# A change to a kernel

A Trainium2 kernel in raw Bass. Each change is traced through the code before it is run; then its result is given, and at the end why.

## The inputs

From the reference program:

~~~python
D_MODEL = 1024
BATCH = 1
SEQ = 1024
DEPTH = 1
CHUNK = 64
Q_BLOCK = 128
MLA_HEADS = 8
QK_NOPE_DIM = 64
QK_ROPE_DIM = 32
QK_HEAD_DIM = QK_NOPE_DIM + QK_ROPE_DIM
V_HEAD_DIM = 64
Q_LORA_RANK = 256
KV_LORA_RANK = 128
ROPE_THETA = 10000.0
CONV_WIDTH = D_MODEL // 2
CONV_KERNEL = 31
N_BRANCHES = 2
N_GROUPS = 4
EXPERTS_PER_GROUP = 8
N_EXPERTS = N_GROUPS * EXPERTS_PER_GROUP
TOP_K_IN_GROUP = 2
EXPERT_FF = 256
EPS = 1e-6
IN_SIZES = (Q_LORA_RANK, KV_LORA_RANK, QK_ROPE_DIM, 2 * CONV_WIDTH, N_BRANCHES * D_MODEL)
IN_COLS = sum(IN_SIZES)
IN_SPLITS = tuple(int(v) for v in np.cumsum(IN_SIZES)[:-1])
kernel_name = "hybrid_mla_conformer_hiermoe_block"
~~~

The reference program's inputs, by name, type and shape:

~~~text
x: float32 [1, 1024, 1024]
positions: int32 [1, 1024]
g_mix: float32 [1, 1024]
w_in: float32 [1, 1024, 3488]
g_q_lora: float32 [1, 256]
w_uq: float32 [1, 256, 768]
g_kv_lora: float32 [1, 128]
w_ukv: float32 [1, 128, 1024]
g_qk_q: float32 [1, 96]
g_qk_k: float32 [1, 96]
w_o_mla: float32 [1, 512, 1024]
w_dw: float32 [1, 31, 512]
b_dw: float32 [1, 512]
g_conv_ln: float32 [1, 512]
b_conv_ln: float32 [1, 512]
w_conv_out: float32 [1, 512, 1024]
b_gates: float32 [1, 2048]
w_out: float32 [1, 1024, 1024]
g_ffn: float32 [1, 1024]
w_group_router: float32 [1, 1024, 4]
b_group_router: float32 [1, 4]
w_expert_router: float32 [1, 1024, 32]
b_expert_router: float32 [1, 32]
w_e_gate: float32 [1, 32, 1024, 256]
w_e_up: float32 [1, 32, 1024, 256]
w_e_down: float32 [1, 32, 256, 1024]
~~~

## The kernel

This version passes the check below. Parts that the changes do not touch are left out, as marked.

~~~python
import concourse.bass as bass
from concourse import mybir
from contextlib import ExitStack
F32 = mybir.dt.float32
F32R = mybir.dt.float32r
BF16 = mybir.dt.bfloat16
I32 = mybir.dt.int32
U32 = mybir.dt.uint32
ALU = mybir.AluOpType
ACT = mybir.ActivationFunctionType
AX = mybir.AxisListType
P = 128
D = 1024
T = 1024
NTILE = T // P
KD = D // P
HEADS, NOPE, ROPE, VD = 8, 64, 32, 64
QK = NOPE + ROPE
HALF = ROPE // 2
QL, KVL = 256, 128
DOWN = QL + KVL + ROPE
CW = 512
NC = CW // P
TAPS = 31
PAD = TAPS - 1
NG, EPG, FF = 4, 8, 256
NE = NG * EPG
EPS = 1e-6
CHUNK = 64
MASKED = -1e30
THETA = 10000.0
OVB = 2 * T // P
MAXB = OVB + NE
SLOTS = 4
DSLOTS = 3
NBT = MAXB + SLOTS
NTAB = 64
GLU_UNITS = 2 * NC
GATE_UNITS = 2 * D // P
IN_UNITS = GLU_UNITS + GATE_UNITS
OUT_UNITS = D // P
TAPS_PER_UNIT = 7
LO_SPLIT = 5
LN_UNIT = 20
def build(nc, x, positions, g_mix, w_in, g_q_lora, w_uq, g_kv_lora, w_ukv, g_qk_q, g_qk_k,
# ... lines 46 to 48 left out
    K = 1024
    base = (nc.sbuf_base + 127) // 128 * 128
    at = {"top": base}
    def place(name, shape, dt, offset):
        return nc.alloc_sbuf_tensor_at(name, shape, dt, offset=offset)
    def room(nbytes):
        o = at["top"]
        at["top"] += (nbytes + 31) // 32 * 32
        assert at["top"] <= nc.sbuf_usable_end, at["top"]
        return o
    def small(name, shape, dt=F32):
        n = 2 if dt == BF16 else 4
        for s in shape[1:]:
            n *= s
        return place(name, shape, dt, room(n))
# ... lines 64 to 78 left out
    UW = T + PAD
    up = [place(f"up{c}", [P, UW], F32, o) for c, o in enumerate((R3 + 16 * K, R3 + 20 * K + 256, R2 + 48 * K, R2 + 56 * K))]
    sg = place("sg", [P, T], F32, R3 + 25 * K)
    QTO = room(8 * K)
# ... lines 83 to 117 left out
    ONO = room(2 * K)
    On = place("On", [P, HEADS * VD], F32, ONO)
    QDO = room(NTILE * DOWN * 4)
# ... lines 121 to 126 left out
    wout_hi = [place(f"wout_hi{k}", [P, D], F32R, o) for k, o in enumerate(
        (R6 + 8 * K, R6 + 16 * K, R6 + 12 * K, R6 + 20 * K, QTO, QTO + 4 * K, QDO, QDO + 4 * K))]
    ident = small("ident", [P, P])
    mean_w = small("mean_w", [P, P])
    mrow = small("mrow", [1, 2, P], BF16)
    before = small("before", [P, P], BF16)
# ... lines 133 to 135 left out
    V_GM, V_BG, V_BD, V_GL, V_BL, V_GQ, V_GK, V_NQ, V_NK = 0, 8, 24, 28, 32, 36, 38, 39, 40
    NV = 41
# ... lines 138 to 212 left out
    h2_d = nc.dram_tensor("h2_rows", (T, D), F32, kind="Internal").ap()
    first_d = nc.dram_tensor("first", (2, P), F32, kind="Internal").ap()
    pb = nc.alloc_psum_tensor("pb", [P, 8, 512], F32)
    def banks(a, n):
        return pb[:, a:a + n, :].rearrange("p b f -> p (b f)")
    ctx = ExitStack()
    with ctx:
        ctx.enter_context(nc.allow_non_contiguous_dma(reason="small per-channel vectors"))
        def sem(name):
            return ctx.enter_context(nc.semaphore(name))
# ... lines 223 to 249 left out
        x1_ps, x1_ok, ss7, rs7, h2_ok, h2t_ps, h2t_ok, lg_ps, lg_ok = [sem(n) for n in
            ("x1_ps", "x1_ok", "ss7", "rs7", "h2_ok", "h2T_ps", "h2T_ok", "logits_ps", "logits_ok")]
# ... lines 252 to 271 left out
        VALUE_COL, GATE_COL, LOGIT_COL = DOWN, DOWN + CW, DOWN + 2 * CW
        PREP = ["qdT", "q0", "q1", "kv0", "kv1", "qT0", "kT0", "qT1", "kT1"]
        GU_BANK = (2, 6)
        WOUT_ORDER = (4, 5, 6, 0, 1, 2, 7, 3)
        EARLY = ((NTILE - 1) * HEADS + 4, (NTILE - 1) * HEADS + 5)
        def slots(j, h, part):
            got = [("oT", j - 1)] if (h, part) == (2, 1) and j else []
            nxt = {(0, 0): "qdT", (0, 1): "q0", (1, 0): "q1", (1, 1): "kv0", (2, 0): "kv1", (4, 1): "qT0", (5, 1): "kT0", (6, 1): "qT1", (7, 1): "kT1"}
            return got + ([(nxt[h, part], j + 1)] if j + 1 < NTILE and (h, part) in nxt else [])
# ... lines 281 to 286 left out
        SMALL_VECS = ((V_GM, g_mix, 8), (V_BG, b_gates, 16), (V_BD, b_dw, 4), (V_GL, g_conv_ln, 4),
# ... lines 288 to 308 left out
            def load_unit(b, col):
                sp.dma_start(ws_raw[:, b, :, :], win_v[:, :, bass.ds(col, P)]).then_inc(ws_in[b], 16)
# ... lines 311 to 346 left out
            def load_gu(e):
                b = e % SLOTS
                sp.dma_start(wgu_raw[:, b, 0, :, :].rearrange("p (o i) f -> p o (i f)", i=2), w_e_gate[0, e].rearrange(pair, p=P, i=2)).then_inc(w_in0[b], 16)
                sp.dma_start(wgu_raw[:, b, 1, :, :].rearrange("p (o i) f -> p o (i f)", i=2), w_e_up[0, e].rearrange(pair, p=P, i=2)).then_inc(w_in0[b], 16)
            def load_down(e):
                b = e % DSLOTS
                sp.dma_start(wed_raw[:, b, :, :], w_e_down[0, e].rearrange("(k p) f -> p k f", p=P)).then_inc(w_in1[b], 16)
            def confirm_gu(e):
                sp.wait_ge(w_in0[e % SLOTS], 32 * (e // SLOTS + 1))
                sp.sem_inc(gu_here, 1)
            def confirm_down(e):
                sp.wait_ge(w_in1[e % DSLOTS], 16 * (e // DSLOTS + 1))
                sp.sem_inc(down_here, 1)
# ... lines 360 to 392 left out
        def _(pool):
            g = nc.gpsimd
            n = [0]
            def link(ins):
                n[0] += 1
                ins.then_inc(pch, 1)
                pool.wait_ge(pch, n[0])
            link(g.memset(ident[:, :], 0.0))
            g.affine_select(out=ident[:, :], in_=ident[:, :], compare_op=ALU.not_equal, fill=1.0, base=0,
                            pattern=[[-1, P]], channel_multiplier=1).then_inc(ident_ok, 1)
            g.memset(mean_w[:, :], 1.0 / CW)
# ... lines 404 to 417 left out
            g.memset(mrow[:, 1, CHUNK:P], MASKED)
            g.iota(trow[:, :], pattern=[[P, NTILE]], base=-T, channel_multiplier=1, allow_small_or_imprecise_dtypes=True)
            g.iota(home[:, :], pattern=[[P, NE]], base=0, channel_multiplier=0, allow_small_or_imprecise_dtypes=True)
            g.iota(down4[:, :], pattern=[[-1, NG]], base=NG, channel_multiplier=0, allow_small_or_imprecise_dtypes=True)
            g.iota(down32[:, :], pattern=[[-1, NE]], base=NE, channel_multiplier=0, allow_small_or_imprecise_dtypes=True)
            g.iota(io7[:, :], pattern=[[P, 7]], base=P, channel_multiplier=0, allow_small_or_imprecise_dtypes=True)
            g.iota(up32[:, :], pattern=[[1, NE]], base=1, channel_multiplier=0, allow_small_or_imprecise_dtypes=True)
            g.iota(pcol[:, :], pattern=[[1, 1]], base=0, channel_multiplier=1, allow_small_or_imprecise_dtypes=True)
            g.iota(io4[:, :], pattern=[[SLOTS, MAXB // SLOTS]], base=0, channel_multiplier=0, allow_small_or_imprecise_dtypes=True).then_inc(consts, 1)
            def rstd(dst, src, count, power):
                link(g.tensor_scalar(dst, src, 1.0 / count, EPS, ALU.mult, ALU.add))
                return g.tensor_tensor(dst, dst, power, ALU.pow)
            for j in range(NTILE):
# ... lines 431 to 455 left out
            for j in range(NTILE):
                pool.wait_ge(ss7, j + 1)
                rstd(rs1[:, j:j + 1], ss1[:, j:j + 1], D, mhalf[:, 0, 0:1]).then_inc(rs7, 1)
            g.iota(iop[:, :], pattern=[[1, P]], base=0, channel_multiplier=0, allow_small_or_imprecise_dtypes=True)
            g.iota(iob[:, :], pattern=[[1, NBT]], base=0, channel_multiplier=0, allow_small_or_imprecise_dtypes=True).then_inc(iota_ok, 1)
            pool.wait_ge(a_ok, NTILE)
            for b in range(2):
                g.memset(hg[b][:, :], 0.0).then_inc(hg_zero, 1)
            for b in range(2):
                pool.dma_start(first_d[b:b + 1, :].rearrange("a p -> p a"), ident[:, 0:1]).then_inc(y_out[b], 16)
            for i in range(2):
                pool.wait_ge(h2_out[i], 16 * NTILE // 2)
            def gather(b, count, made):
                if made is not None:
                    pool.wait_ge(hgt_ps, made)
                    g.tensor_tensor(icol[b][:, :], stok[:, bass.ds(count - 1, 1)], zero_i[:, :], ALU.add).then_inc(ic_ok, 1)
                pool.wait_ge(ic_ok, count)
                pool.sem_inc(pch, 1)
                g.indirect_dma_start(out=hg[b][:, :], out_offset=None, in_=h2_d,
                                     in_offset=bass.IndirectOffsetOnAxis(ap=icol[b][:, 0:1].bitcast(U32), axis=0),
                                     bounds_check=T - 1, oob_is_err=False).then_inc(hg_in[b], 16)
            def scatter(b, count, before):
                g.tensor_tensor(rcol[b][:, :], stok[:, bass.ds(count - 1, 1)], zero_i[:, :], ALU.add).then_inc(rc_ok, 1)
                pool.wait_ge(rc_ok, count)
                pool.wait_ge(y_a, count + 1)
                pool.sem_inc(pch, 1)
                pool.wait_ge(y_out[1 - b], before)
                pool.sem_inc(pch, 1)
                g.indirect_dma_start(out=out[0], out_offset=bass.IndirectOffsetOnAxis(ap=rcol[b][:, 0:1].bitcast(U32), axis=0),
                                     in_=yb[b][:, :], in_offset=None, compute_op=ALU.add,
                                     bounds_check=T - 1, oob_is_err=False).then_inc(y_out[b], 16)
# ... lines 487 to 502 left out
        def _(act):
# ... lines 504 to 506 left out
            def sumsq(j):
                act.wait_ge(x_in[j], 16)
                if j:
                    act.wait_ge(s_ss, j)
                a.activation(sqj[:, :], xs[:, j, :], ACT.Square, accum_out=ss1[:, j:j + 1]).then_inc(s_ss, 1)
            def down_out(j):
                act.wait_ge(dn_ps, j + 1)
                a.activation(qd[:, j, :], pb[:, 6 + j % 2, 0:DOWN], ACT.Copy).then_inc(dn_ev, 1)
                act.wait_ge(dn_ev, j + 1)
                if j:
                    act.wait_ge(ss3_ok, j)
                for s, (lo, hi) in enumerate(((0, QL), (QL, QL + KVL), (QL + KVL, DOWN))):
                    i = a.activation(sq3[:, lo:hi], qd[:, j, lo:hi], ACT.Square, accum_out=ss3[:, s, j:j + 1])
                i.then_inc(ss3_ok, 1)
# ... lines 521 to 533 left out
            def unit_hi(u):
                act.wait_ge(ws_in[u % 2], 16 * (u // 2 + 1) if u < IN_UNITS else 16 * (IN_UNITS // 2) + 32 * ((u - IN_UNITS) // 2 + 1))
                if u >= 2:
                    act.wait_ge(u_mm, u - 1)
                a.activation(ws[0][:, u % 2, :, :], ws_raw[:, u % 2, :, :], ACT.Copy).then_inc(u_hi, 1)
            def misc(kind, t):
                s = at_stage[kind, t]
                M = pb[:, 7, :]
# ... lines 542 to 605 left out
            def exps(n):
                j, h = divmod(n, HEADS)
                w = (j + 1) * P
                act.wait_ge(mx_ok, n + 1)
                if n >= 2:
                    act.wait_ge(pt_ok, n - 1)
                a.activation(pr[:, n % 2, 0:w], banks(2 * (n % 2), 2)[:, 0:w], ACT.Exp,
                             bias=nmax[:, n % 2:n % 2 + 1], accum_out=rsum[:, j % 2, h:h + 1]).then_inc(ex_ok, 1)
# ... lines 614 to 641 left out
            def wout_half(k):
                if k in (0, 2):
                    act.wait_ge(u_mm, IN_UNITS + OUT_UNITS - 1 + k // 2)
                a.activation(wout_hi[k][:, :], wout[:, k, :], ACT.Copy).then_inc(wo_hi_ok, 1)
# ... lines 646 to 659 left out
            def half_two(j):
                act.wait_ge(h2t_ps, j + 1)
                if j >= 2:
                    act.wait_ge(lg_ps, j - 1)
                a.activation(h2T[:, j % 2, :, :], banks(4, 2).rearrange("p (k t) -> p k t", k=KD), ACT.Copy).then_inc(h2t_ok, 1)
# ... lines 665 to 675 left out
            def table(col):
                return btab_i[0:1, bass.ds(col, 1)]
            def expert_of(n, i):
                return act.value_load(table(i * SLOTS + n), min_val=1, max_val=NE)
            def expert_hi(q, h, e):
                ks = slice(h * (KD // 2), (h + 1) * (KD // 2))
                raw = wgu_raw[:, 0, :, ks, :] if e is None else wgu_raw[:, bass.ds((e + (SLOTS - 1)) % SLOTS, 1), :, ks, :].rearrange("p o g k f -> p (o g) k f")
                if e is not None and h == 0:
                    act.wait_ge(gu_here, e)
                a.activation(wgu_hi[q % 2][:, :, ks, :], raw, ACT.Copy).then_inc(gu_hi, 1)
            def down_hi(q, i, e):
                act.wait_ge(down_here, e)
                act.wait_ge(y_ps, i * SLOTS + (q + 1))
                for h in range(2):
                    a.activation(wed_hi[:, h, :], wed_raw[:, bass.ds((e + (DSLOTS - 1)) % DSLOTS, 1), h, :].rearrange("p o f -> p (o f)"), ACT.Copy).then_inc(dn2_hi, 1)
            def silu(q, i):
                nth = i * SLOTS + (q + 1)
                act.wait_ge(gu_ps, nth)
                a.activation(sil[:, :], pb[:, GU_BANK[q % 2], 0:FF], ACT.Silu).then_inc(sil_ok, 1)
            def gathered_hi(q, count):
                act.wait_ge(hgt_ps, count)
                a.activation(hgT[q % 2][0][:, :, :], banks(0, 2).rearrange("p (k t) -> p k t", k=KD), ACT.Copy).then_inc(hgt_hi, 1)
            act.wait_ge(x1_out, 16 * NTILE)
# ... lines 699 to 740 left out
        def _(dve):
            v = nc.vector
            n = [0]
            def link(ins):
                n[0] += 1
                ins.then_inc(dch, 1)
                dve.wait_ge(dch, n[0])
            def row_scale(j):
                dve.wait_ge(s_rs, j + 1)
                v.tensor_scalar(xs[:, j, :], xs[:, j, :], rs1[:, j:j + 1], None, ALU.mult).then_inc(s_xn, 1)
# ... lines 751 to 762 left out
            def lo_half(j):
                dve.wait_ge(s_hi, j + 1)
                v.tensor_tensor(hT[1][:, :, j * P:(j + 1) * P], hp[:, j % 2, :, :],
                                hT[0][:, :, j * P:(j + 1) * P].bitcast(F32), ALU.subtract).then_inc(s_lo, 1)
# ... lines 767 to 779 left out
            def unit_lo(u):
                dve.wait_ge(u_hi, u + 1)
                if u >= 2:
                    dve.wait_ge(u_mm, u - 1)
                v.tensor_tensor(ws[1][:, u % 2, :, :], ws_raw[:, u % 2, :, :], ws[0][:, u % 2, :, :].bitcast(F32), ALU.subtract).then_inc(u_lo, 1)
            def tap(k):
                c, t = divmod(k, TAPS)
                w = dwc[:, t * NC + c:t * NC + c + 1]
                src = up[c][:, t:t + T]
                if t == 0:
                    link(v.tensor_scalar(cv[:, c, :], src, w, vcol[:, V_BD + c:V_BD + c + 1], ALU.mult, ALU.add))
                else:
                    i = v.scalar_tensor_tensor(out=cv[:, c, :], in0=src, scalar=w, in1=cv[:, c, :], op0=ALU.mult, op1=ALU.add)
                    if t < TAPS - 1:
                        link(i)
                    else:
                        i.then_inc(conv_done, 1)
            def rotary_angles():
# ... lines 798 to 801 left out
                TWO_PI = 6.283185307179586
# ... lines 803 to 810 left out
                PI = 3.1415925
# ... lines 812 to 819 left out
                def gain(w, half):
                    return gqk[:, w, NOPE + half * HALF:NOPE + (half + 1) * HALF].unsqueeze(1).broadcast_to([P, NTILE, HALF])
# ... lines 822 to 832 left out
            def misc(kind, t):
                s = at_stage[kind, t]
                M = pb[:, 7, :]
# ... lines 836 to 891 left out
            def rowmax(n):
                j, h = divmod(n, HEADS)
                dve.wait_ge(sc_ok, n + 1)
                if n >= 2:
                    dve.wait_ge(ex_ok, n - 1)
                v.tensor_reduce(out=nmax[:, n % 2:n % 2 + 1], in_=banks(2 * (n % 2), 2)[:, 0:(j + 1) * P],
                                axis=AX.X, op=ALU.max, negate=True).then_inc(mx_ok, 1)
            def conv_lo(c):
                dve.wait_ge(sp_hi, c + 1)
                v.tensor_tensor(aT[1][:, 4 + 2 * c:6 + 2 * c, :], cv[:, 2 * c:2 * c + 2, :], aT[0][:, 4 + 2 * c:6 + 2 * c, :].bitcast(F32), ALU.subtract).then_inc(sp_lo, 1)
# ... lines 902 to 930 left out
            for c in range(2):
                dve.wait_ge(sp_hi, c + 3)
                v.tensor_tensor(aT[1][:, 2 * c:2 * c + 2, :], attnT[:, 2 * c:2 * c + 2, :], aT[0][:, 2 * c:2 * c + 2, :].bitcast(F32), ALU.subtract).then_inc(sp_lo, 1)
            def wout_rest(k, count):
                dve.wait_ge(wo_hi_ok, count)
                v.tensor_tensor(wout_lo[:, k, :], wout[:, k, :], wout_hi[k][:, :].bitcast(F32), ALU.subtract).then_inc(wo_lo_ok, 1)
            def merged_lo(c):
                dve.wait_ge(mg_hi_ok, c + 1)
                v.tensor_tensor(mg[1][:, c, :], gates[:, c, :], mg[0][:, c, :].bitcast(F32), ALU.subtract).then_inc(mg_lo_ok, 1)
# ... lines 940 to 955 left out
            def logits_out(j):
                dve.wait_ge(lg_ps, j + 1)
                v.tensor_copy(lg[:, j, :], pb[:, 6, 0:NG])
                v.tensor_copy(le[:, j, :], pb[:, 6, NG:NG + NE]).then_inc(lg_ok, 1)
# ... lines 960 to 997 left out
            def row(t, n):
                return t.unsqueeze(1).broadcast_to([P, NTILE, n])
# ... lines 1000 to 1019 left out
            def flat(t):
                return t.rearrange("p c j -> p (c j)").unsqueeze(2)
            def count(t, n):
                return t.unsqueeze(1).broadcast_to([P, 2 * NTILE, n])
            v.tensor_tensor(ohp[:, :, :], flat(plo[:, :, :]).broadcast_to([P, 2 * NTILE, P]), count(iop[:, :], P), ALU.is_equal)
            link(v.tensor_tensor(ohb[:, :, :], flat(phi[:, :, :]).broadcast_to([P, 2 * NTILE, NBT]), count(iob[:, :], NBT), ALU.is_equal))
            for c in range(2):
                i = v.tensor_tensor(ohbt[:, c * NTILE:(c + 1) * NTILE, :], ohb[:, c * NTILE:(c + 1) * NTILE, :], trow[:, :].unsqueeze(2).broadcast_to([P, NTILE, NBT]), ALU.mult)
# ... lines 1028 to 1050 left out
            def expert_of(n, i):
                return dve.value_load(btab_i[0:1, bass.ds(i * SLOTS + n, 1)], min_val=1, max_val=NE)
            def expert_lo(q, h, i, e):
                ks = slice(h * (KD // 2), (h + 1) * (KD // 2))
                dve.wait_ge(gu_hi, i * (2 * SLOTS) + (2 * q + h + 1))
                v.tensor_tensor(wgu_lo[q % 2][:, :, ks, :], wgu_raw[:, bass.ds((e + (SLOTS - 1)) % SLOTS, 1), :, ks, :].rearrange("p o g k f -> p (o g) k f"), wgu_hi[q % 2][:, :, ks, :].bitcast(F32), ALU.subtract).then_inc(gu_lo, 1)
            def gathered_lo(b, count):
                dve.wait_ge(hgt_hi, count)
                v.tensor_tensor(hgT[b][1][:, :, :], banks(0, 2).rearrange("p (k t) -> p k t", k=KD), hgT[b][0][:, :, :].bitcast(F32), ALU.subtract).then_inc(hgt_ok, 1)
            for i in range(2):
# ... lines 1061 to 1073 left out
            def middle(q, i):
                nth = i * SLOTS + (q + 1)
                dve.wait_ge(sil_ok, nth)
                v.tensor_tensor(mid[:, :], sil[:, :], pb[:, GU_BANK[q % 2], FF:2 * FF], ALU.mult).then_inc(mid_ok, 1)
            def down_lo(q, i, e):
                for h in range(2):
                    dve.wait_ge(dn2_hi, i * (2 * SLOTS) + (2 * q + h + 1))
                    v.tensor_tensor(wed_lo[:, h, :], wed_raw[:, bass.ds((e + (DSLOTS - 1)) % DSLOTS, 1), h, :].rearrange("p o f -> p (o f)"), wed_hi[:, h, :].bitcast(F32), ALU.subtract).then_inc(dn2_lo, 1)
# ... lines 1082 to 1089 left out
                    middle(q + 1, i)
                if left > 3:
                    e[q + 3] = expert_of(q + 3, i)
                    expert_lo(q + 3, 0, i, e[q + 3])
                if left > 1:
                    down_lo(q + 1, i, e[q + 1])
            middle(0, 0)
            e2 = expert_of(2, 0)
            expert_lo(2, 0, 0, e2)
            down_lo(0, 0, e0)
            with dve.Fori(0, last) as i:
                e = {n: expert_of(n, i) for n in (1, 2)}
                for q in range(SLOTS):
                    dve_block(q, i, SLOTS, e)
            e = {n: expert_of(n, last) for n in (1, 2)}
            for q in range(SLOTS):
                dve_block(q, last, SLOTS - q, e)
        @block.tensor
        def _(pe):
            t_ = nc.tensor
            def three(out, w, m, start, stop):
                t_.matmul(out, w(0), m(0), start=start, stop=False)
                t_.matmul(out, w(0), m(1), start=False, stop=False)
                return t_.matmul(out, w(1), m(0), start=False, stop=stop)
            def scaled_T(j):
                pe.wait_ge(s_xn, j + 1)
                if j == 0:
                    pe.wait_ge(ident_ok, 1)
                if j >= 2:
                    pe.wait_ge(s_hp, j - 1)
                for k in range(KD):
                    i = t_.transpose(banks(2 * (j % 2), 2)[:, k * P:(k + 1) * P], xs[:, j, k * P:(k + 1) * P], ident[:, :])
                i.then_inc(s_xt, 1)
            scaled_T(0)
            pe.wait_ge(consts, 1)
            pe.wait_ge(small_in, 16 * 13)
            pe.wait_ge(vec_c, 1)
            t_.transpose(pb[:, 6, 0:NV], vecs[0:NV, :], ident[0:NV, 0:NV])
            t_.transpose(pb[:, 6, 64:64 + TAPS * NC], dwr[:, :], ident[0:TAPS * NC, 0:TAPS * NC])
            t_.transpose(pb[:, 6, 256:256 + NTILE], posf[:, :], ident[0:NTILE, 0:NTILE]).then_inc(vec_t, 1)
            scaled_T(1)
            for j in range(NTILE):
                if j + 2 < NTILE:
                    scaled_T(j + 2)
                if j == 0:
                    pe.wait_ge(dn_lo, 2)
                pe.wait_ge(s_lo, j + 1)
                if j >= 2:
                    pe.wait_ge(dn_ev, j - 1)
                for k in range(KD):
                    i = three(pb[:, 6 + j % 2, 0:DOWN], lambda s: hT[s][:, k, j * P:(j + 1) * P], lambda s: wdn[s][:, k, :], k == 0, k == KD - 1)
                i.then_inc(dn_ps, 1)
            def misc(kind, t):
                s = at_stage[kind, t]
                M = pb[:, 7, :]
                if s:
                    pe.wait_ge(m_free, s)
                if kind == "qdT":
                    pe.wait_ge(qd_ok, 1)
                    for c in range(3):
                        i = t_.transpose(M[:, c * P:(c + 1) * P], qd[:, t, c * P:(c + 1) * P], ident[:, :])
                if kind in ("q0", "q1"):
                    pe.wait_ge(uq_in, 16)
                    c0 = 4 * QK * (kind == "q1")
                    for k in range(2):
                        i = t_.matmul(M[:, 0:4 * QK], qdT[:, k, :], wuq[:, k, c0:c0 + 4 * QK], start=(k == 0), stop=(k == 1))
                if kind in ("kv0", "kv1"):
                    pe.wait_ge(ukv_in, 16)
                    c0 = 512 * (kind == "kv1")
                    i = t_.matmul(M, qdT[:, 2, :], wukv[:, c0:c0 + 512], start=True, stop=True)
                if kind in ("qT0", "qT1", "kT0", "kT1"):
                    src = qn if kind[0] == "q" else kn if t else kn_first
                    pe.wait_ge(qk_ok, 2 * t + (1 if kind[0] == "q" else 2))
                    h0 = 4 * (kind[2] == "1")
                    for h in range(4):
                        i = t_.transpose(M[0:QK, h * P:(h + 1) * P], src[:, h0 + h, :], ident[:, :])
                if kind == "oT":
                    pe.wait_ge(on_ok, t + 1)
                    for c in range(4):
                        i = t_.transpose(M[:, c * P:(c + 1) * P], On[:, c * P:(c + 1) * P], ident[:, :])
                i.then_inc(m_full, 1)
            def unit(b, between=None):
                for f in range(2):
                    for k in range(KD):
                        if between and (f, k) in between:
                            misc(between[f, k], 0)
                        i = three(pb[:, 2 * b + 2 + f, :], lambda s: ws[s][:, b, k, :], lambda s: hT[s][:, k, f * 512:(f + 1) * 512], k == 0, k == KD - 1)
                i.then_inc(u_mm, 1)
            for b in range(2):
                pe.wait_ge(u_lo, b + 1)
                unit(b)
            with pe.Fori(1, LN_UNIT // 2) as i:
                for b in range(2):
                    pe.wait_ge(u_lo, i * 2 + (b + 1))
                    pe.wait_ge(u_ev, i * 2 + (b - 1))
                    unit(b)
            for u in range(LN_UNIT, IN_UNITS):
                pe.wait_ge(u_lo, u + 1)
                pe.wait_ge(u_ev, u - 1)
                if u < IN_UNITS - 1:
                    unit(u % 2)
                else:
                    pe.wait_ge(ln_sd, 1)
                    unit(u % 2, {(0, 0): "qdT", (0, 4): "q0", (0, 7): "q1", (1, 2): "kv0", (1, 5): "kv1"})
                if u == LN_UNIT:
                    pe.wait_ge(conv_done, NC)
                    for f in range(2):
                        for c in range(NC):
                            i = t_.matmul(pb[:, f, :], mean_w[:, :], cv[:, c, f * 512:(f + 1) * 512], start=(c == 0), stop=(c == NC - 1))
                    i.then_inc(ln_mu, 1)
                if u == LN_UNIT + 1:
                    for c in range(NC):
                        pe.wait_ge(ln_sq, c + 1)
                        for f in range(2):
                            i = t_.matmul(pb[:, 6 + f, :], mean_w[:, :], lnt[c][:, f * 512:(f + 1) * 512], start=(c == 0), stop=(c == NC - 1))
                    i.then_inc(ln_var, 1)
            def scores(n):
                j, h = divmod(n, HEADS)
                w = (j + 1) * P
                if h % 4 == 0:
                    pe.wait_ge(m_free, at_stage[f"kT{h // 4}", j] + 1)
                if n >= 2:
                    pe.wait_ge(ex_ok, n - 1)
                S = banks(2 * (n % 2), 2)
                for f in range(0, w, 512):
                    e = min(w, f + 512)
                    t_.matmul(S[:, f:e], qT[0:QK, j % 2, h * P:(h + 1) * P], kT[0:QK, h, f:e], start=True, stop=(e < w))
                t_.matmul(S[:, w - P:w], mrow[0:1, 0, :], mrow[0:1, 1, :], start=False, stop=True).then_inc(sc_ok, 1)
            def probs_T(n):
                j, h = divmod(n, HEADS)
                pe.wait_ge(ex_ok, n + 1)
                if n >= 1:
                    pe.wait_ge(pt_d, n)
                    if (n - 1) // HEADS >= 4:
                        pe.wait_ge(pt_a, n - 4 * HEADS)
                for k in range(j + 1):
                    i = t_.transpose(banks(4, 2)[:, k * P:(k + 1) * P], pr[:, n % 2, k * P:(k + 1) * P], ident[:, :])
                i.then_inc(pt_ok, 1)
            def pv(n):
                j, h = divmod(n, HEADS)
                pe.wait_ge(pt_d, n + 1)
                if j >= 4:
                    pe.wait_ge(pt_a, n + 1 - 4 * HEADS)
                if h == 0 and j:
                    pe.wait_ge(on_ok, j)
                for k in range(j + 1):
                    i = t_.matmul(pb[:, 6, h * VD:(h + 1) * VD], pT[:, n % 2, k * P:(k + 1) * P], vv[:, k, h * VD:(h + 1) * VD], start=(k == 0), stop=(k == j))
                i.then_inc(pv_ok, 1)
            pe.wait_ge(ln_y, 1)
            pe.wait_ge(u_ev, IN_UNITS)
            for k in PREP[5:]:
                misc(k, 0)
            scores(0)
            scores(1)
            for n in range(NTILE * HEADS):
                j, h = divmod(n, HEADS)
                probs_T(n)
                for k, t in slots(j, h, 0):
                    misc(k, t)
                if n + 2 < NTILE * HEADS:
                    scores(n + 2)
                for k, t in slots(j, h, 1):
                    misc(k, t)
                pv(n)
            misc("oT", NTILE - 1)
            pe.wait_ge(m_free, len(order))
            def branches(b, first=False):
                for br_ in (1, 0):
                    for f in range(2):
                        for k in range(4):
                            if first and f == 0 and k % 2 == 0:
                                pe.wait_ge(sp_lo, 1 + k // 2 + 2 * (1 - br_))
                            i = three(pb[:, 4 * b + 2 * br_ + f, :], lambda s: ws[s][:, b, 4 * br_ + k, :],
                                      lambda s: aT[s][:, 4 * br_ + k, f * 512:(f + 1) * 512], k == 0, k == 3)
                i.then_inc(u_mm, 1)
            for b in range(2):
                pe.wait_ge(u_lo, IN_UNITS + b + 1)
                branches(b, b == 0)
            with pe.Fori(1, OUT_UNITS // 2) as i:
                for b in range(2):
                    pe.wait_ge(u_lo, i * 2 + (IN_UNITS + b + 1))
                    pe.wait_ge(yab_used, i * 2 + (b - 1))
                    branches(b)
            pe.wait_ge(wo_lo_ok, 6)
            pe.wait_ge(mg_lo_ok, OUT_UNITS - 1)
            wout_pair = (lambda k: wout_hi[k][:, :], lambda k: wout_lo[:, k, :])
            def h2_T(j):
                pe.wait_ge(h2_ok, j + 1)
                if j >= 1:
                    pe.wait_ge(h2t_ok, j)
                for k in range(KD):
                    i = t_.transpose(banks(4, 2)[:, k * P:(k + 1) * P], h2[:, j % 2, k * P:(k + 1) * P], ident[:, :])
                i.then_inc(h2t_ps, 1)
            def logits(j):
                pe.wait_ge(h2t_ok, j + 1)
                if j >= 1:
                    pe.wait_ge(lg_ok, j)
                for k in range(KD):
                    t_.matmul(pb[:, 6, 0:NG + NE], h2T[:, j % 2, k, :], wr[:, k, :], start=(k == 0), stop=False)
                t_.matmul(pb[:, 6, 0:NG + NE], one_row[0:1, :], br[0:1, :], start=False, stop=True).then_inc(lg_ps, 1)
            for j in range(NTILE):
                if j >= 2:
                    pe.wait_ge(x1_ok, j - 1)
                for f in range(2):
                    for n, k in enumerate(WOUT_ORDER):
                        if j == 0 and f == 0 and k in (2, 3):
                            pe.wait_ge(wo_lo_ok, 5 + k)
                        if j == 0 and f == 0 and k == OUT_UNITS - 1:
                            pe.wait_ge(mg_lo_ok, OUT_UNITS)
                        i = three(pb[:, 2 * (j % 2) + f, :], lambda s: mg[s][:, k, j * P:(j + 1) * P], lambda s: wout_pair[s](k)[:, f * 512:(f + 1) * 512], n == 0, n == KD - 1)
                if j == 0:
                    pe.wait_ge(gff_in, 16 * 5)
                i.then_inc(x1_ps, 1)
                if j >= 1:
                    h2_T(j - 1)
                if j >= 2:
                    logits(j - 2)
            logits(NTILE - 2)
            h2_T(NTILE - 1)
            logits(NTILE - 1)
            pe.wait_ge(a_ok, NTILE)
            N = NE * (NTILE + 1)
            t_.matmul(pb[:, 0, 0:N], before[:, :], ab[:, :, :].rearrange("p j e -> p (j e)"), start=True, stop=False)
            for j in range(NTILE):
                i = t_.matmul(pb[:, 0, NE * (j + 1):N].rearrange("p (j e) -> p j e", e=NE), ones_b[:, :],
                              ab[:, j:j + 1, :].broadcast_to([P, NTILE - j, NE]), start=False, stop=(j == NTILE - 1))
            i.then_inc(rc_ps, 1)
            pe.wait_ge(ohpb_ok, 1)
            for m in range(2 * NTILE):
                i = t_.matmul(pb[:, 6, 0:NBT], ohp[:, m, :], ohbt[:, m, :], start=(m == 0), stop=(m == 2 * NTILE - 1))
            i.then_inc(slot_ps, 1)
            pe.wait_ge(btab_ok, 1)
            t_.matmul(pb[0:1, 5, 0:NTAB], btab[:, :], ident[:, 0:NTAB], start=True, stop=True).then_inc(btab_ps, 1)
            pe.wait_ge(wt_ok, 1)
            for m in range(2 * NTILE):
                i = t_.matmul(pb[:, 7, 0:NBT], ohp[:, m, :].bitcast(F32), ohb[:, m, :], start=(m == 0), stop=(m == 2 * NTILE - 1))
            i.then_inc(swt_ps, 1)
            pe.sem_inc(y_a, 1)
            pe.sem_inc(y_ps, 1)
            def gather_T(b, gathers, evacuated):
                pe.wait_ge(hg_in[b], gathers)
                if evacuated is not None:
                    pe.wait_ge(hgt_ok, evacuated)
                cols = hg[b][:, :].rearrange("t (o p i) -> t o i p", p=P, i=2)
                for k in range(KD):
                    i = t_.transpose(banks(0, 2)[:, k * P:(k + 1) * P], cols[:, k // 2, k % 2, :], ident[:, :])
                i.then_inc(hgt_ps, 1)
            def gate_up(q, i, h):
                nth = i * SLOTS + (q + 1)
                if h == 0:
                    pe.wait_ge(hgt_ok, nth)
                pe.wait_ge(gu_lo, i * (2 * SLOTS) + (2 * q + 1 + h))
                for k in range(h * (KD // 2), (h + 1) * (KD // 2)):
                    m = three(pb[:, GU_BANK[q % 2], :], lambda s: hgT[q % 2][s][:, k, :], lambda s: (wgu_lo if s else wgu_hi)[q % 2][:, :, k, :], k == 0, k == KD - 1)
                if h == 1:
                    m.then_inc(gu_ps, 1)
            def mid_T(q, i):
                pe.wait_ge(mid_ok, i * SLOTS + (q + 1))
                for f in range(2):
                    m = t_.transpose(pb[:, 3, f * P:(f + 1) * P], mid[:, f * P:(f + 1) * P], ident[:, :])
                m.then_inc(mt_ps, 1)
            def down(q, i):
                nth = i * SLOTS + (q + 1)
                pe.wait_ge(mt_ok, nth)
                pe.wait_ge(dn2_lo, i * (2 * SLOTS) + (2 * q + 2))
                pe.wait_ge(y_a, nth)
                for h in range(2):
                    for f in range(2):
                        m = three(pb[:, 4 + h, :], lambda s: midT[s][:, f, :], lambda s: (wed_lo if s else wed_hi)[:, f, h * 512:(h + 1) * 512], f == 0, f == 1)
                m.then_inc(y_ps, 1)
            def pe_block(q, i, nxt, more):
                if nxt:
                    gate_up((q + 1) % SLOTS, i + (q + 1) // SLOTS, 0)
                mid_T(q, i)
                if more:
                    gather_T(q % 2, i * (8 * SLOTS) + 16 * (q // 2 + 2), i * SLOTS + (q + 2))
                if nxt:
                    gate_up((q + 1) % SLOTS, i + (q + 1) // SLOTS, 1)
                down(q, i)
            gather_T(0, 16, None)
            gather_T(1, 16, 1)
            gate_up(0, 0, 0)
            gate_up(0, 0, 1)
            pe.wait_ge(bexp_ok, 1)
            last = pe.value_load(ntrip_i[0:1, 0:1], min_val=NE // SLOTS - 1, max_val=MAXB // SLOTS - 1)
            with pe.Fori(0, last) as i:
                for q in range(SLOTS):
                    pe_block(q, i, True, True)
            for q in range(SLOTS):
                pe_block(q, last, q + 1 < SLOTS, q < SLOTS - 2)
_INS = ["x", "positions", "g_mix", "w_in", "g_q_lora", "w_uq", "g_kv_lora", "w_ukv", "g_qk_q", "g_qk_k",
        "w_o_mla", "w_dw", "b_dw", "g_conv_ln", "b_conv_ln", "w_conv_out", "b_gates", "w_out", "g_ffn",
        "w_group_router", "b_group_router", "w_expert_router", "b_expert_router",
        "w_e_gate", "w_e_up", "w_e_down"]
_OUTS = [((1, T, D), "float32")]
def kernel(**inputs):
    import numpy as np
    import concourse.bacc as bacc
    from concourse.bass_utils import run_bass_kernel_spmd
    nc = bacc.Bacc("TRN2", target_bir_lowering=False, num_devices=1, dynamic_dma_scratch_size=4096)
    arrays, args = {}, []
    for name in _INS:
        a = np.ascontiguousarray(inputs[name])
        arrays[f"in_{name}"] = a
        args.append(nc.dram_tensor(f"in_{name}", a.shape, mybir.dt.from_np(a.dtype), kind="ExternalInput").ap())
    for i, (shape, dtype) in enumerate(_OUTS):
        args.append(nc.dram_tensor(f"out_{i}", shape, mybir.dt.from_np(np.dtype(dtype)), kind="ExternalOutput").ap())
    build(nc, *args)
    r = run_bass_kernel_spmd(nc, [arrays], core_ids=[0])
    return r.results[0]["out_0"]
~~~

## The check

Each version is built for the chip and then run in the instruction-level simulator with its race detector on. The run must end, and the outputs must be finite and agree with the reference within bounds. A version can fail by a data race, a semaphore race, a deadlock, NaN or inf, wrong values, a read of memory that it has not written, or a refusal by the build. The simulator fills memory that was never written with NaN and refuses most reads of bytes that still belong to an earlier tile. The race detector takes semaphore waits and drains, with what follows from them, as order. Queue order serves between TensorE's matmuls and transposes, except in the row-tile case below; on another engine it does not order a compute instruction's write after an earlier compute instruction's read, whatever the distance. It also counts as data races, when nothing orders them, two engines on one PSUM bank and 32-partition quadrant, reads included; two matmuls from different row tiles of one tiling mode into one bank and quadrant; and two Pool instructions in which different Q7 cores both read or both write the same 16 partitions, the cores being counted from each operand's start partition. A wait on an engine's compute instruction covers its earlier compute instructions. Most reads of SBUF or PSUM bytes last written under another tensor's name are refused, padding included.

## Change 1, to the kernel above

~~~diff
--- before.py
+++ after.py
@@ -1287,6 +1287,9 @@
                 for k in range(KD):
                     t_.matmul(pb[:, 6, 0:NG + NE], h2T[:, j % 2, k, :], wr[:, k, :], start=(k == 0), stop=False)
                 t_.matmul(pb[:, 6, 0:NG + NE], one_row[0:1, :], br[0:1, :], start=False, stop=True).then_inc(lg_ps, 1)
+            def keep_busy(count):
+                for _ in range(count):
+                    t_.matmul(pb[:, 3, 0:P], ident[:, :], ident[:, :], start=True, stop=True)
             for j in range(NTILE):
                 if j >= 2:
                     pe.wait_ge(x1_ok, j - 1)
@@ -1304,9 +1307,12 @@
                     h2_T(j - 1)
                 if j >= 2:
                     logits(j - 2)
+            keep_busy(5)
             logits(NTILE - 2)
             h2_T(NTILE - 1)
+            keep_busy(3)
             logits(NTILE - 1)
+            keep_busy(12)
             pe.wait_ge(a_ok, NTILE)
             N = NE * (NTILE + 1)
             t_.matmul(pb[:, 0, 0:N], before[:, :], ab[:, :, :].rearrange("p j e -> p (j e)"), start=True, stop=False)
@@ -1314,12 +1320,14 @@
                 i = t_.matmul(pb[:, 0, NE * (j + 1):N].rearrange("p (j e) -> p j e", e=NE), ones_b[:, :],
                               ab[:, j:j + 1, :].broadcast_to([P, NTILE - j, NE]), start=False, stop=(j == NTILE - 1))
             i.then_inc(rc_ps, 1)
+            keep_busy(34)
             pe.wait_ge(ohpb_ok, 1)
             for m in range(2 * NTILE):
                 i = t_.matmul(pb[:, 6, 0:NBT], ohp[:, m, :], ohbt[:, m, :], start=(m == 0), stop=(m == 2 * NTILE - 1))
             i.then_inc(slot_ps, 1)
             pe.wait_ge(btab_ok, 1)
             t_.matmul(pb[0:1, 5, 0:NTAB], btab[:, :], ident[:, 0:NTAB], start=True, stop=True).then_inc(btab_ps, 1)
+            keep_busy(3)
             pe.wait_ge(wt_ok, 1)
             for m in range(2 * NTILE):
                 i = t_.matmul(pb[:, 7, 0:NBT], ohp[:, m, :].bitcast(F32), ohb[:, m, :], start=(m == 0), stop=(m == 2 * NTILE - 1))
@@ -1367,6 +1375,7 @@
                     gate_up((q + 1) % SLOTS, i + (q + 1) // SLOTS, 1)
                 down(q, i)
             gather_T(0, 16, None)
+            keep_busy(4)
             gather_T(1, 16, 1)
             gate_up(0, 0, 0)
             gate_up(0, 0, 1)
~~~

### Trace

1. The diff in order.
 - New helper `keep_busy(count)`: PE matmuls with `ident` as both operands into `pb[:, 3, 0:P]`. There is no wait and no increment.
 - `keep_busy(5)` after the output-projection loop, before `logits(NTILE - 2)`.
 - `keep_busy(3)` after `h2_T(NTILE - 1)`, and `keep_busy(12)` after `logits(NTILE - 1)`.
 - `keep_busy(34)` after the `rc_ps` increment, and `keep_busy(3)` after `btab_ps`.
 - `keep_busy(4)` between `gather_T(0, 16, None)` and `gather_T(1, 16, 1)`.

2. Operands. `ident = small("ident", [P, P])` is F32 in SBUF, 128 by 128, and the output is 128 fp32 columns, 512 bytes of one 2 KiB bank. PE waits `ident_ok` in `scaled_T(0)` and uses `ident` in its transposes from then on. K=128 and M=128 fill the array, so no other row tile arises. The values are finite and no printed line reads them. This is legal.

3. Do the increments still mark the right work? Each one hangs on its own producing matmul, before or after the filler. The filler increments nothing, so no semaphore count changes and no deadlock or semaphore race arises.

4. What does bank 3 hold at `keep_busy(5)`? The projection writes `pb[:, 2 * (j % 2) + f, :]`. Tile 0 takes banks 0 and 1, tile 1 takes 2 and 3, tile 6 takes 0 and 1, tile 7 takes 2 and 3. For j=7, f=1, bank 3 gets columns 512..1023 of the last tile. The filler lands on columns 512..639 of that tile.

5. Which waits stand between that group and the filler? On trip 2 `pe.wait_ge(x1_ok, j - 1)` asks for 1, on trip 7 for 6. Tiles 0..5 are then consumed, which frees bank 3 of tile 5 for tile 7. After `x1_ps` reaches 8 comes `h2_T(6)`, with `h2_ok` >= 7 and `h2t_ok` >= 6; then `logits(5)`, with `h2t_ok` >= 6 and `lg_ok` >= 5. None of these asks for `x1_ok` >= 8, and each names work on tile 6 or earlier.

6. Could one of them cover the tile 7 read through queue order? A wait on a compute instruction covers earlier compute instructions of the same engine. So `h2_ok` >= 7 would do it only if its engine had read tile 7 from PSUM before writing `h2` of tile 6. Those lines are left out. The data chain of `h2` tile 6 needs `x1` tile 6, its sum of squares (`ss7`) and `rs7` >= 7; nothing in it needs tile 7. `lg_ok` >= 5 is `logits_out(4)`, which waits only on `lg_ps`. The printed lines give no order.

7. Consequence. The tile 7 reader starts on `x1_ps` >= 8, while PE proceeds through eight transposes and nine small matmuls to the filler. PE is held back by nothing that the reader signals. The Trainium skill's PSUM page states that a TensorE write and a VectorE or ScalarE read on one bank and quadrant at once raise a collision, whether or not the bytes are the same. The filler touches all four quadrants of bank 3, and its bytes overlap too. On a late read the identity would also replace part of the sum.

8. The later fillers. `h2_T(7)` waits `h2_ok` >= 8, and `h2` of tile 7 derives from `x1` of tile 7. So the fillers of 3 and 12 follow the bank 3 read. `keep_busy(34)` sits among groups in banks 0, 6, 5 and 7. The next `keep_busy(3)` follows bank 5 and precedes bank 7. No printed access by another engine uses bank 3 there.

9. `keep_busy(4)`. Banks 0 and 1 hold the gathered transposes, so ACT and DVE reading them do not meet bank 3. Its next user is `mid_T(0, 0)`, which writes `pb[:, 3, 0:256]` from PE itself, after `mid_ok` >= 1. The PSUM page says that matmuls land in issue order, and the transposes overwrite. This place closes.

10. Weighing. Every filler but the first closes. The first, `keep_busy(5)`, rewrites bank 3 while tile 7 may still be read there, and the visible waits stop at `x1_ok` >= 6 and `h2_ok` >= 7. An unseen reader order, for example with tile 7 ahead of `h2` tile 6, would close it. The forecast is a data race on bank 3; wrong values would be the second consequence.

Verdict before the run: it fails with a data race (chance of passing: 35 in 100).

### Result

The version failed with a data race.

~~~text
PsumBankConflict: PSUM bank conflict (core 0): PE WRITE(pb) and the earlier DVE READ(pb) both use PSUM bank 3, partitions 0-31, and nothing orders them: the earlier instruction is DVE instruction #572 and engine PE is only synchronized with DVE instructions through #555.
Prior Instruction I-4456 : DVE TensorTensor wait:S[xb_in1]>=64 out=[dt.float32@x1_95_set+7168:[[8192, 128], [1, 1024]]] in=[dt.float32@xb_96_set+1024:[[2048, 128], [1, 1024]], dt.float32@pb_set+1024:[[4096, 128], [1, 1024]]] op=AluOpType.add  update:S[x1_ok]++1
Current Instruction I-8188 :  PE Matmult out=[dt.float32@pb_set+1536:[[4096, 128], [1, 128]]] in=[dt.float32@ident_131_set:[[128, 128], [1, 128]], dt.float32@ident_131_set:[[128, 128], [1, 128]]] start_tensor_calc=True stop_tensor_calc=True tile_size=(128, 128) tile_position=(0, 0) 
~~~

## Trying a fix

Steps 5 to 7 found this fault. DVE #572, the add into tile 7 (`x1_95_set+7168`), reads bank 3 from column 0; I-8188 is the first matmul of `keep_busy(5)`, and PE has DVE's order only through #555. The filler must follow `h2_ok` >= 8.

~~~diff
--- before.py
+++ after.py
@@ -1308,8 +1308,7 @@
                 if j >= 2:
                     logits(j - 2)
-            keep_busy(5)
             logits(NTILE - 2)
             h2_T(NTILE - 1)
-            keep_busy(3)
+            keep_busy(8)
             logits(NTILE - 1)
             keep_busy(12)
~~~

`h2_T(NTILE - 1)` waits `h2_ok` >= 8, and `h2` of tile 7 is computed from the output of DVE #572, so all eight fillers follow that read. The five keep their number and gain no wait, so no deadlock can come of it; a wait on `x1_ok` might have met an unseen DVE order. What remains is a left-out access to bank 3 beside the later fillers, which the first report could have hidden. That is unlikely. Chance of passing: 88 in 100.

The patched version passed the check.

The run confirms the patch, though it was not run on a chip. That `h2` of tile 7 is computed from the output of DVE #572 rests on left-out lines; the passing run bears out the order. It cures the fault: all 61 fillers stay, in bank 3, and no wait is added. It gives up the five filler matmuls before `logits(NTILE - 2)` and `h2_T(NTILE - 1)`, so nothing fills that place now. "The filler must follow `h2_ok` >= 8" is too strong: a filler in a bank with no pending reader needs no such order.

## Why change 1 failed

The rule that decides is in the check and in the PSUM page of the Trainium skill: two engines on one bank and quadrant need an order, whatever bytes they touch. Before the change, the next PE write to bank 3 after the projection was `mid_T(0, 0)`, far behind the wait `h2_ok` >= 8. On a chip the same overlap would raise `PSUM_COLLISION` with wrong read data, and a late read would find identity values in columns 512 to 639 of the tile.

The trace in hindsight. The forecast was right. Steps 4 to 7 decided it. The message settles the doubt that step 6 left open over the unseen lines: PE had no order with the read of tile 7.

Step 8 rests on left-out lines when it says that the fillers of 3 and 12 "follow the bank 3 read". The first run stopped earlier, but the patched version passed with all its fillers in bank 3, which bears out steps 8 and 9 in the checker.

To carry over. When filler matmuls are added to a PSUM bank, find the last group that used the same quadrants of this bank and check that a wait already passed by PE covers its reader on the other engine, directly or through a chain of waits, not just the readers of earlier tiles.
